# A change to a kernel

A Trainium2 kernel in raw Bass. Each change is traced through the code before it is run; then its result is given, and at the end why.

## The inputs

From the reference program:

~~~python
D_MODEL = 1024
BATCH = 1
SEQ = 128
DEPTH = 2
DEC_BATCH = 1
DEC_SEQ = 1024
PAST_LEN = 128
GRID_W = 64
HEAD_DIM = 64
D_POOL = D_MODEL // 4
D_ATTN = D_MODEL // 2
D_DELTA = D_MODEL // 4
D_MIX = D_POOL + D_ATTN + D_DELTA
POOL_WINDOWS = (2, 4, 8, 16)
N_POOL_GROUPS = 4
POOL_GROUP_DIM = D_POOL // N_POOL_GROUPS
N_Q_HEADS = D_ATTN // HEAD_DIM
N_KV_HEADS = 2
Q_PER_KV = N_Q_HEADS // N_KV_HEADS
D_KV = N_KV_HEADS * HEAD_DIM
N_DELTA_HEADS = D_DELTA // HEAD_DIM
CONV_K = 4
CHUNK = 64
Q_BLOCK = 128
ROPE_THETA = 10000.0
EPS = 1e-6
IN_WIDTHS = (D_POOL, D_POOL, D_ATTN, D_KV, D_KV, D_ATTN, 3 * D_DELTA, 2 * N_DELTA_HEADS, 2 * N_DELTA_HEADS, D_DELTA)
D_IN = sum(IN_WIDTHS)
kernel_name = "hybrid_pool_gqa_deltanet_diffusion_step"
~~~

The reference program's inputs, by name, type and shape:

~~~text
x_prompt: float32 [1, 128, 1024]
x_sample: float32 [1, 1024, 1024]
cache_attn_k: float32 [1, 2, 128, 2, 64]
cache_attn_v: float32 [1, 2, 128, 2, 64]
state_delta: float32 [1, 2, 2, 4, 64, 64]
c: float32 [1, 1024]
c_ctx: float32 [1024]
w_mod: float32 [2, 1024, 3072]
b_mod: float32 [2, 3072]
norm_pre: float32 [2, 1024]
norm_post: float32 [2, 1024]
w_in: float32 [2, 1024, 2832]
w_out: float32 [2, 1024, 1024]
pool_w: float32 [2, 4, 64, 64]
pool_scale: float32 [2, 256]
q_norm: float32 [2, 64]
k_norm: float32 [2, 64]
conv_w: float32 [2, 4, 768]
a_log: float32 [2, 2, 4]
dt_bias: float32 [2, 2, 4]
o_norm: float32 [2, 64]
~~~

## The kernel

This version passes the check below. Parts that the changes do not touch are left out, as marked.

~~~python
from contextlib import ExitStack
import concourse.bass as bass
from concourse import mybir
F32 = mybir.dt.float32
F32R = mybir.dt.float32r
ALU = mybir.AluOpType
ACT = mybir.ActivationFunctionType
AX_X = mybir.AxisListType.X
AX_XY = mybir.AxisListType.XY
P = 128
DEPTH = 2
D = 1024
# ... lines 13 to 47 left out
class Sems:
    def __init__(self, nc, ctx, stage):
        self.nc, self.ctx, self.stage, self.all = nc, ctx, stage, []
    def __call__(self, name):
        s = self.ctx.enter_context(self.nc.semaphore(f"{self.stage}_{name}"))
        self.all.append(s)
# ... lines 54 to 1021 left out
            def _(dve):
                def phase(j, name):
                    t, jj = turn_tile(j), j % 2
                    if name == "gb":
                        dve.wait_ge(gb_in[j % 3], 32 * (j // 3 + 1))
                        if j >= 1:
                            dve.wait_ge(ea_out, 2 * j)
                        for d in range(2):
                            nc.vector.tensor_tensor(mixed(D[d][:]), GB[:, j % 3, d].rearrange("p (h i) -> p h i", i=CHUNK),
                                                    m["cmix"][:, t, 4 * d:4 * d + 4].unsqueeze(2).broadcast_to([P, 4, CHUNK]), ALU.add)
                        dve.drain()
                        for d in range(2):
                            nc.vector.tensor_tensor(mixed(D[d][:]), mixed(D[d][:]),
                                                    local[:, L_NEG + d, :].unsqueeze(1).broadcast_to([P, 4, CHUNK]),
                                                    ALU.add).then_inc(gb_add, 1)
                    elif name == "gram":
                        dve.wait_ge(gram_mm, j + 1)
                        for d in range(2):
                            dve.wait_ge(d_exp, 2 * j + d + 1)
                            nc.vector.tensor_tensor(
                                EA[d][:, j % 3].rearrange("p a x n i -> p a x (n i)"),
                                ps[:, 4:6, 0:2 * P].rearrange("p a (x c) -> p a x c", c=P),
                                D[d][:].rearrange("p a n i -> p a (n i)").unsqueeze(2).broadcast_to([P, 2, 2, P]),
                                ALU.mult).then_inc(ea_out, 1)
                    elif name[0] == "y":
                        i = int(name[1])
                        for d in range(2):
                            dve.wait_ge(y_mm[d], 5 * j + i)
                            x = TR[d][:, jj, 0 if i < 5 else 1]
                            nc.vector.tensor_tensor(x, x, heads(2 + d), ALU.subtract).then_inc(y_out[d], 1)
                            if i < 5:
                                dve.wait_ge(y_out[d], 5 * j + i)
                                nc.vector.transpose(TR[d][:, jj, 1], x).then_inc(r_out[d], 1)
                    elif name in ("t00", "t01"):
                        d = int(name[2])
                        dve.wait_ge(r0_done, 2 * j + d + 1)
                        nc.vector.transpose(TR[d][:, jj, 0], TR[d][:, jj, 1]).then_inc(t0_out, 1)
                    elif name in ("gpq0", "gpq1"):
                        d = int(name[3])
                        dve.wait_ge(gq_out[d], j + 1)
                        dve.wait_ge(diag_done, 2 * j + d + 1)
                        nc.vector.tensor_tensor(gqp(d, t)[:, :, 2], ps[:, 6:8, 2 * P:3 * P].rearrange("p c (n e) -> p c n e", e=HD),
                                                diag[d][:, jj], ALU.add).then_inc(p_out[d], 1)
                delta_order(phase)
                n_out = 0
                for s in range(SCAN + 1):
                    if s < SCAN:
                        for d in range(2):
                            t, c = scan_chunk(s, d)
                            dve.wait_ge(s_mm[d], s + 1)
                            nc.vector.tensor_tensor(S[d][:, S_CTX if s == 1 else s + 1], ps[:, d, 0:P].rearrange("p (n e) -> p n e", e=HD),
                                                    gqp(d, t)[:, c, 1], ALU.add).then_inc(s_done[d], 1)
                    for t in OUTPUTS.get(s, []):
                        b = 2 + 2 * (n_out % 2)
                        dve.wait_ge(o_mm, n_out + 1)
                        o = of[:, t, :].rearrange("p (n a e) -> p a n e", n=2, a=2)
                        nc.vector.tensor_tensor(o, ps[:, b:b + 2, 0:P].rearrange("p a (n e) -> p a n e", e=HD), o,
                                                ALU.add).then_inc(o_out, 1)
                        n_out += 1
                attn["vector"](dve, out)
        sem.all += attn["sems"].all + out["sems"].all
        clear(nc, sem)
LAT_KEYS = N_LAT + P
N_KEYS = LAT_KEYS + N_CTX
KT_LAT, KT_CTX = LAT_KEYS // P, N_KEYS // P - 1
QB = 512
PAIRS = [None] + [(4 * b, g, hp) for b in range(N_LAT // QB) for g in range(NKV) for hp in range(2)]
BASE = [0] + [1 + KT_LAT * i for i in range(len(PAIRS) - 1)]
STEPS_OF = [1] + [KT_LAT] * (len(PAIRS) - 1)
ATTN_STEPS = [(p, kt) for p, n in enumerate(STEPS_OF) for kt in range(n)]
ASKS = [(p, i) for p in range(len(PAIRS)) for i in range(2)]
CALLS = [(0, 0, None), (0, 1, None)] + [(p, i, blk) for p in range(1, len(PAIRS)) for i in range(2) for blk in range(4)]
OUT_BLOCKS = [2, 3, 4, 5, 6, 7, 0, 1]
POOL_ADDS = tuple(range(1, KT_LAT))
EXTRA_GATES = [(k, i) for k in (6, 7, 4, 5) for i in range(3)]
def attention_slots():
    first = [("hi", 0, 0), ("hi", 0, 1), ("hi", 1, 0), ("hi", 1, 1), ("max", 0, 0, None), ("max", 0, 1, None)]
    first += [("max", 1, 0, b) for b in range(4)] + [("max", 1, 1, 0), ("lo", 0, 0), ("max", 1, 1, 1), ("lo", 0, 1), ("max", 1, 1, 2),
                                                     ("lo", 1, 0), ("max", 1, 1, 3), ("lo", 1, 1), ("hi", 2, 0)]
    slots = [[] for _ in range(len(ATTN_STEPS) + KT_LAT)]
# ... lines 1102 to 1111 stand in the diff
    for p, b in enumerate(BASE):
        end = b + STEPS_OF[p] - 1
        at = end + (1 if p == 0 else 3)
        slots[at].append(("sum", p))
        for i in range(4):
            slots[at + (0 if p == 0 else 1) + i].append(("recip", p, i))
        slots[at + 5].append(("norm", p))
        slots[at + 6].append(("gate", p))
    for t in range(NT):
        slots[5 + 2 * t].append(("oscale", t))
        slots[8 + 2 * t].append(("o", t))
    for n, (k, i) in enumerate(EXTRA_GATES):
        slots[23 + 3 * n].append(("gate", k, i))
    slots[1].append(("osum",))
    rank = {"max": 0, "recip": 2, "norm": 3, "gate": 3, "osum": 4, "oscale": 5, "hi": 6, "lo": 7, "sum": 8, "o": 9}
    return first, [sorted(s, key=lambda x: rank[x[0]]) for s in slots]
def attention(nc, io, m, l, ctx, memory, au_out, o_out, state_out_done):
    sem = Sems(nc, ctx, "attn")
    def sb(name, shape, dt=F32):
        return memory.enter_context(nc.sbuf_tensor(f"attn_{name}", shape, dt))
    osq, oss = sb("osq", [P, NT, 256]), sb("oss", [P, 64])[:, 0:NT * 4].rearrange("p (t h) -> p t h", h=4)
    pr, accp, gt = sb("pr", [P, 4, 2, QB]), sb("accp", [P, 2, 2, QB]), sb("gt", [P, 2, QB])
    rc, QL = sb("rc", [P, 2, QB]), sb("QL", [P, 2, 2, QB], F32R)
    khl = sb("khl", [P, KT_CTX + 1, NKV, P])
    qhh, ql, ck = sb("qhh", [P, 4, 4, P]), sb("ql", [P, 4, 4, HD + 2]), sb("ck", [P, NKV * HD])
    KH, KO = sb("KH", [P, NKV, N_KEYS], F32R), sb("KO", [P, NKV, N_KEYS], F32R)
    QH = sb("QH", [P, 3, 2, QB], F32R)
    cvv, onc = sb("cv", [P, NKV * HD]), sb("onc", [P, 1])
    cache_in, on_in, kv_out = sem("cache_in"), sem("on_in"), sem("kv_out")
    ones_done, k_high, k_split, k_turned, k_act, k_copied, q_high = (
        sem(n) for n in ("ones_done", "k_high", "k_split", "k_turned", "k_act", "k_copied", "q_high"))
    turned, turn_copied = sem("turned"), sem("turn_copied")
    o_sq, o_ss, o_root, o_ready = (sem(n) for n in ("o_sq", "o_ss", "o_root", "o_ready"))
    q_split, mx_product, mx_read = sem("q_split"), sem("mx_product"), sem("mx_read")
    st_done, p_done, pv_done = sem("st_done"), sem("p_done"), sem("pv_done")
    pool_added, recip, o_done = sem("pool_added"), sem("recip"), sem("o_done")
    g_in, gated = [sem(f"g_in{i}") for i in range(2)], sem("gated")
    ps, z, br, of = m["ps"], m["z"], m["br"], m["of"]
    first, slots = attention_slots()
    gate_items = [x for s in slots for x in s if x[0] == "gate"]
    steps, last_pair = slots[:len(ATTN_STEPS)], [x for s in slots[len(ATTN_STEPS):] for x in s]
    turn = {}
    for item in first + [x for s in slots for x in s]:
        if item[0] in ("hi", "lo", "sum", "o"):
            turn[item] = len(turn)
    call_number = {c: n for n, c in enumerate(CALLS)}
    early = 10
    pool_adds = {(p, kt): n + 1 for n, (p, kt) in enumerate(
        [(p, kt) for p in range(1, len(PAIRS)) for kt in POOL_ADDS])}
    def groups(p):
        return (0, 1) if p == 0 else (PAIRS[p][1], PAIRS[p][1])
    def key_tile(p, kt):
        return KT_CTX if p == 0 else kt
    def values(p, kt, e):
        k, g = key_tile(p, kt), groups(p)[e]
        if k == KT_CTX - 1:
            return cvv[:, HD * g:HD * g + HD]
        return z[:, CTX if k == KT_CTX else k, 640 + HD * g:640 + HD * g + HD]
    def queries(p, i):
        if p == 0:
            return z[:, CTX, 256 * i:256 * i + 256].rearrange("p (h d) -> p h d", d=HD)
        t0, g, hp = PAIRS[p]
        c0 = 256 * g + P * hp
        return z[:, t0 + 2 * i:t0 + 2 * i + 2, c0:c0 + P].rearrange("p t (h d) -> p h t d", d=HD)
    def blocks(x, p):
        return x if p == 0 else x.rearrange("p (h t) d -> p h t d", t=2)
    def query_columns(x, p, i):
        if p == 0:
            return x[:, i, :]
        return x[:, :, 256 * i:256 * i + 256]
    def turned_columns(rows, p):
        return ps[rows, 7, :] if p == 0 else ps[rows, 7, :].rearrange("p (h c) -> p h c", h=2)
    def call_bank(n):
        return 0 if n < early and n % 2 else 4
    def gate_columns(item):
        if len(item) == 3:
            _, k, i = item
            return k, QB * i, min(QB, T - QB * i)
        t0, g, hp = PAIRS[item[1]]
        return 2 * g + hp, P * t0, QB
# ... lines 1192 to 1218 left out
        for n, item in enumerate(gate_items):
# ... lines 1220 to 1228 left out
    def gpsimd(pool):
        def split(p, i):
            n = ASKS.index((p, i))
            if n >= 4:
                is_turned(pool, "hi", *ASKS[n - 4])
                is_turned(pool, "lo", *ASKS[n - 4])
# ... lines 1235 to 1280 left out
                pool.wait_ge(o_ss, 1)
                nc.gpsimd.tensor_scalar(oss, oss, 1.0 / HD, EPS, ALU.mult, ALU.add)
                pool.drain()
                nc.gpsimd.tensor_tensor(oss, oss, m["mhalf"][:, 0:36].rearrange("p (t h) -> p t h", h=4),
                                        ALU.pow).then_inc(o_root, 1)
            for q in range(2, len(PAIRS)):
                if q >= 3 and n == BASE[q] - 14:
                    split(q, 0)
                if n == max(BASE[q] - 11, 0):
                    split(q, 1)
    def scalar(act, out):
        def copied(what, dst, src, scale=1.0):
            is_turned(act, *what)
            nc.scalar.activation(dst, src, ACT.Copy, scale=scale).then_inc(turn_copied, 1)
        def evict(item):
            if item[0] == "hi":
                _, p, i = item
                copied(item, query_columns(QH[:, p % 3], p, i), turned_columns(slice(0, P), p))
            elif item[0] == "lo":
                _, p, i = item
                r = slice(0, HD + 1)
                copied(item, query_columns(QL[r, p % 2], p, i), turned_columns(r, p))
            elif item[0] == "sum":
                p = item[1]
                if p >= 2:
                    act.wait_ge(o_done, p - 1)
                copied(item, rc[:, p % 2], ps[:, 7, :])
            elif item[0] == "o":
                t = item[1]
                copied(item, br[:, 4:6, t * P:t * P + P], ps[:, 7, 0:256].rearrange("p (b c) -> p b c", c=P), onc[:])
        def exponentials(n):
            for e in range(2):
                act.wait_ge(st_done, 2 * n + e + 1)
                if e == 0 and n >= 4:
                    used_up(act, n - 4)
                nc.scalar.activation(pr[:, n % 4, e], ps[:, e, :], ACT.Exp, scale=HD ** -0.5).then_inc(p_done, 1)
        def key_high(j):
            if j == 4:
                act.wait_ge(cache_in, 32)
            for ks, k in keys_of(j):
                last = nc.scalar.activation(khl[:, ks, :, 0:HD].bitcast(F32R), k, ACT.Copy)
            last.then_inc(k_high, 1)
        def query_high(p, i):
            n = ASKS.index((p, i))
            for e in range(2):
                last = nc.scalar.activation(blocks(qhh[:, n % 4, :, HD * e:HD * e + HD], p).bitcast(F32R), queries(p, i), ACT.Copy)
            last.then_inc(q_high, 1)
        def keys_turned(j):
            act.wait_ge(k_turned, j + 1)
            nc.scalar.activation(KH[:, :, 256 * j:256 * j + 256], ps[:, K_BANKS[j], :].rearrange("p (g c) -> p g c", g=2),
                                 ACT.Copy).then_inc(k_act, 1)
        def keys_copied(j):
            act.wait_ge(k_act, j + 1)
            nc.scalar.activation(KO[0:HD, :, 256 * j:256 * j + 256], KH[0:HD, :, 256 * j:256 * j + 256],
                                 ACT.Copy).then_inc(k_copied, 1)
        for j in range(4):
            key_high(j)
        query_high(0, 0)
        keys_turned(0)
        keys_turned(1)
        query_high(0, 1)
        keys_turned(2)
        keys_turned(3)
        key_high(4)
        query_high(1, 0)
        keys_turned(4)
        evict(("hi", 0, 0))
        query_high(1, 1)
        evict(("hi", 0, 1))
        for j in range(3):
            keys_copied(j)
        evict(("hi", 1, 0))
        for j in range(3, 5):
            keys_copied(j)
        act.wait_ge(on_in, 32)
        evict(("hi", 1, 1))
        act.wait_ge(state_out_done, 32)
        for q in range(4):
            out["grow_copy"](act, q)
        for item in first[4:]:
# ... lines 1361 to 1370 stand in the diff
                out["weights_high"](act, 0)
        out["scalar"](act, lambda: evict(("sum", len(PAIRS) - 1)))
    def turn_start(pe, item):
        if turn[item] >= 1:
            pe.wait_ge(turn_copied, turn[item])
        else:
            pe.wait_ge(k_act, len(K_BANKS))
    def query_turn(pe, p, i):
        n = ASKS.index((p, i))
        turn_start(pe, ("hi", p, i))
        pe.wait_ge(q_split, n + 1)
        for blk in range(4):
            last = nc.tensor.transpose(ps[:, 7, P * blk:P * blk + P], qhh[:, n % 4, blk, :], m["ident"])
        last.then_inc(turned, 1)
    def key_turn(pe, j):
        pe.wait_ge(k_split, j + 1)
        if j >= 2:
            pe.wait_ge(k_act, j - 1)
        for g in range(NKV):
            for i in range(2):
                c = 256 * g + P * i
                last = nc.tensor.transpose(ps[:, K_BANKS[j], c:c + P], khl[:, 2 * j + i, g, :], m["ident"])
        last.then_inc(k_turned, 1)
    def turns(pe, s):
        if s in KEY_TURNS:
            key_turn(pe, KEY_TURNS.index(s))
        if s in QUERY_TURNS:
            query_turn(pe, *ASKS[QUERY_TURNS.index(s)])
    def tensor(pe, out):
        def work(item):
            if item[0] == "hi":
                query_turn(pe, *item[1:])
            elif item[0] == "lo":
                _, p, i = item
                n = ASKS.index((p, i))
                turn_start(pe, item)
                pe.wait_ge(mx_read, call_number[p, i, None if p == 0 else 3] + 1)
                for blk in range(4):
                    last = nc.tensor.transpose(ps[0:HD + 1, 7, P * blk:P * blk + P], ql[:, n % 4, blk, 0:HD + 1], m["ident"])
                last.then_inc(turned, 1)
            elif item[0] == "max":
                _, p, i, blk = item
                n, g = call_number[p, i, blk], i if p == 0 else PAIRS[p][1]
                bank = call_bank(n)
                is_turn_copied(pe, "hi", p, i)
                if n < 2:
                    pe.wait_ge(o_out, NT)
                else:
                    pe.wait_ge(mx_read, n - 1 if n < early else n)
                if p == 0:
                    for h in range(Q_PER_KV):
                        last = nc.tensor.matmul(ps[:, bank, P * h:P * h + P], QH[:, 0, g, P * h:P * h + P],
                                                KH[:, g, LAT_KEYS:N_KEYS], start=True, stop=True)
                else:
                    col = 256 * i + P * (blk % 2)
                    for c in range(3):
                        last = nc.tensor.matmul(ps[:, bank + c, 0:GRP], QH[:, p % 3, blk // 2, col:col + P],
                                                KH[:, g, GRP * c:GRP * c + GRP], start=True, stop=True)
                last.then_inc(mx_product, 1)
            elif item[0] == "sum":
                p = item[1]
                turn_start(pe, item)
                if p == 0:
                    pe.wait_ge(p_done, 2)
                elif p == len(PAIRS) - 1:
                    pe.wait_ge(p_done, 2 * len(ATTN_STEPS))
                    pe.wait_ge(pool_added, pool_adds[p, KT_LAT - 2])
                else:
                    pe.wait_ge(pool_added, pool_adds[p, KT_LAT - 1])
                parts = [pr[:, 0]] if p == 0 else [accp[:, p % 2]]
                if p == len(PAIRS) - 1:
                    parts = [pr[:, (len(ATTN_STEPS) - 1) % 4], accp[:, p % 2]]
                for n, src in enumerate(parts):
                    for e in range(2):
                        last = nc.tensor.matmul(ps[HD * e:HD * e + HD, 7, :], m["ones"][:, 0:HD], src[:, e], start=(n == 0),
                                                stop=(n == len(parts) - 1))
                last.then_inc(turned, 1)
            elif item[0] == "o":
                t = item[1]
                turn_start(pe, item)
                pe.wait_ge(o_ready, t + 1)
                for b in range(2):
                    last = nc.tensor.transpose(ps[:, 7, P * b:P * b + P], of[:, t, P * b:P * b + P], m["ident"])
                last.then_inc(turned, 1)
        def scores(n):
            p, kt = ATTN_STEPS[n]
            k = key_tile(p, kt)
            ks = slice(P * k, P * k + P)
            if n == 0:
                pe.wait_ge(mx_read, early)
                pe.wait_ge(ones_done, 1)
                pe.wait_ge(k_copied, len(K_BANKS))
            if kt == 0:
                is_turn_copied(pe, "lo", p, 1)
            for e in range(2):
                if n >= 1:
                    pe.wait_ge(p_done, 2 * (n - 1) + e + 1)
                g = groups(p)[e]
                nc.tensor.matmul(ps[:, e, :], KH[:, g, ks], QH[:, p % 3, e, :], start=True, stop=False)
                nc.tensor.matmul(ps[:, e, :], KO[0:HD + 1, g, ks], QL[0:HD + 1, p % 2, e, :],
                                 start=False, stop=True).then_inc(st_done, 1)
        def weighted_values(n):
            p, kt = ATTN_STEPS[n]
            if kt == 0 and p >= 2:
                pe.wait_ge(o_done, p - 1)
            pe.wait_ge(p_done, 2 * n + 2)
            for e in range(2):
                nc.tensor.matmul(ps[HD * e:HD * e + HD, 2 + p % 2, :], values(p, kt, e), pr[:, n % 4, e],
                                 start=(kt == 0), stop=(kt == STEPS_OF[p] - 1)).then_inc(pv_done, 1)
        for item in first[4:-1]:
            work(item)
            if item[:3] == ("max", 1, 0):
                out["spread_rows"](pe, item[3])
        pe.wait_ge(cache_in, 32)
# ... lines 1485 to 1494 stand in the diff
        def maximum(p, i, blk):
            n, a = call_number[p, i, blk], ASKS.index((p, i))
            bank = call_bank(n)
            if blk in (None, 0):
                dve.wait_ge(q_split, a + 1)
            dve.wait_ge(mx_product, n + 1)
            if p == 0:
                nc.vector.tensor_reduce(ql[:, a % 4, :, HD], ps[:, bank, :].rearrange("p (h c) -> p h c", c=P), AX_X,
                                        ALU.max).then_inc(mx_read, 1)
            else:
                nc.vector.tensor_reduce(ql[:, a % 4, blk, HD:HD + 1], ps[:, bank:bank + 3, 0:GRP], AX_XY,
                                        ALU.max).then_inc(mx_read, 1)
        def work(item):
            if item[0] == "max":
                maximum(*item[1:])
            elif item[0] == "recip":
                _, p, i = item
                is_turn_copied(dve, "sum", p)
                x = rc[:, p % 2, P * i:P * i + P]
                nc.vector.reciprocal(x, x).then_inc(recip, 1)
            elif item[0] == "norm":
                p = item[1]
                dve.wait_ge(recip, 4 * p + 4)
                dve.wait_ge(pv_done, 2 * (BASE[p] + STEPS_OF[p]))
                acc, r = ps[:, 2 + p % 2, :], rc[:, p % 2]
                if p:
                    t0, g, hp = PAIRS[p]
                    nc.vector.tensor_tensor(br[:, 2 * g + hp, P * t0:P * t0 + QB], acc, r, ALU.mult).then_inc(o_done, 1)
                else:
                    for g in range(2):
                        rows = slice(HD * g, HD * g + HD)
                        for par in range(2):
                            a, b = (x[rows].rearrange("p (n a c) -> p a n c", a=2, c=P)[:, par] for x in (acc, r))
                            last = nc.vector.tensor_tensor(br[HD * par:HD * par + HD, 2 * g:2 * g + 2, P * CTX:P * CTX + P],
                                                           a, b, ALU.mult)
                    last.then_inc(o_done, 1)
            elif item[0] == "gate":
                n = gate_items.index(item)
                dve.wait_ge(g_in[n % 2], 16 * (n // 2 + 1))
                if item == ("gate", 0):
                    dve.wait_ge(o_done, 1)
                    x, g = br[:, 0:4, P * CTX:P * CTX + P], gt[:, n % 2].rearrange("p (e c) -> p e c", c=P)
                else:
                    k, c0, w = gate_columns(item)
                    if len(item) == 2:
                        dve.wait_ge(o_done, item[1] + 1)
                    elif k in (4, 5):
                        is_turn_copied(dve, "o", min(CTX, (c0 + w - 1) // P))
                    x = (br[:, k] if k < 6 else m["pbr"][:, k - 6])[:, c0:c0 + w]
                    g = gt[:, n % 2, 0:w]
                nc.vector.tensor_tensor(x, x, g, ALU.mult).then_inc(gated, 1)
            elif item[0] == "osum":
                dve.wait_ge(o_sq, 1)
                nc.vector.tensor_reduce(oss, osq[:].rearrange("p t (h d) -> p t h d", d=HD), AX_X,
                                        ALU.add).then_inc(o_ss, 1)
            elif item[0] == "oscale":
                t = item[1]
                dve.wait_ge(o_root, 1)
                o = of[:, t].rearrange("p (h d) -> p h d", d=HD)
                nc.vector.tensor_tensor(o, o, oss[:, t].unsqueeze(2).broadcast_to([P, 4, HD]), ALU.mult).then_inc(o_ready, 1)
        for item in first[4:]:
            work(item)
        def normalize_last():
            for item in last_pair:
                work(item)
        for n, items in enumerate(steps):
            for item in items:
                work(item)
            if n in FIRST_COLUMNS:
                out["branches_low"](dve, FIRST_COLUMNS.index(n))
            if n == FIRST_WEIGHTS:
                out["weights_low"](dve, 0)
        out["vector"](dve, normalize_last)
    def first_columns_gated(eng):
        eng.wait_ge(gated, max(gate_items.index(("gate", 4)), gate_items.index(("gate", 5, 2))) + 1)
    def all_but_last_gated(eng):
        eng.wait_ge(gated, len(gate_items) - 1)
    def all_gated(eng):
        eng.wait_ge(gated, len(gate_items))
    def queries_turned(eng):
        is_turned(eng, "lo", len(PAIRS) - 1, 1)
# ... lines 1576 to 1837 left out
def shape_constants():
# ... lines 1839 to 1846 left out
    for d in range(2):
        for n in range(LEVELS):
            s = 2 ** n
            a, b = (j, i) if d == 0 else (i, j)
            local.append((a // (2 * s) == b // (2 * s)) & (a % (2 * s) < s) & (b % (2 * s) >= s))
# ... lines 1852 to 1865 left out
def kernel(x_prompt, x_sample, cache_attn_k, cache_attn_v, state_delta, c, c_ctx, w_mod, b_mod, norm_pre, norm_post,
# ... lines 1867 to 1887 left out
    io = {n: nc.dram_tensor(f"in_{n}", v.shape, mybir.dt.from_np(v.dtype), kind="ExternalInput").ap() for n, v in arrays.items()}
    outs = {"y": (DEPTH, T, D), "new_k": (DEPTH, P, NKV * HD), "new_v": (DEPTH, P, NKV * HD),
            "new_state": (DEPTH, 2 * NDH * HD, HD)}
    for n, shape in outs.items():
# ... lines 1892 to 1895 left out
    r = run_bass_kernel_spmd(nc, [{f"in_{n}": np.ascontiguousarray(v) for n, v in arrays.items()}], core_ids=[0]).results[0]
# ... lines 1897 to 1900 left out
~~~

## The check

Each version is built for the chip and then run in the instruction-level simulator with its race detector on. The run must end, and the outputs must be finite and agree with the reference within bounds. A version can fail by a data race, a semaphore race, a deadlock, NaN or inf, wrong values, a read of memory that it has not written, or a refusal by the build. The simulator fills memory that was never written with NaN and refuses most reads of bytes that still belong to an earlier tile.

## Change 1, to the kernel above

~~~diff
--- before.py
+++ after.py
@@ -1102,10 +1102,10 @@
     for p in range(2, len(PAIRS)):
         b = BASE[p]
         for i in range(4):
-            slots[max(b - 11 + i, 0)].append(("max", p, 0, i))
-            slots[b - 7 + i].append(("max", p, 1, i))
+            slots[b - 11 + i + (p == 2)].append(("max", p, 0, i))
+            slots[b - 7 + i + (p == 2)].append(("max", p, 1, i))
         slots[b - 8].append(("hi", p, 1))
-        slots[b - 6].append(("lo", p, 0))
+        slots[b - 6 + (p == 2)].append(("lo", p, 0))
         slots[b - 2].append(("lo", p, 1))
         if p >= 3:
             slots[b - 12].append(("hi", p, 0))
@@ -1361,10 +1361,10 @@
             evict(item)
         exponentials(0)
         for n, items in enumerate(steps):
+            for item in items:
+                evict(item)
             if n + 1 < len(ATTN_STEPS):
                 exponentials(n + 1)
-            for item in items:
-                evict(item)
             if n in FIRST_COLUMNS:
                 out["branches_high"](act, FIRST_COLUMNS.index(n))
             if n == FIRST_WEIGHTS:
@@ -1485,10 +1485,10 @@
         scores(0)
         work(first[-1])
         for n, items in enumerate(steps):
+            for item in items:
+                work(item)
             if n + 1 < len(ATTN_STEPS):
                 scores(n + 1)
-            for item in items:
-                work(item)
             weighted_values(n)
         out["tensor"](pe, lambda: work(("sum", len(PAIRS) - 1)))
     def vector(dve, out):
~~~

### Trace

1. Hunks in order.
   - Hunk 1, slot tables: for p=2 the ("max",2,0,i), ("max",2,1,i) and ("lo",2,0) items move one slot later where not clamped, and the clamp goes. Touches `slots`, the derived `turn` numbers, PSUM banks 4-6 and 7, `ql`, `QL`, `mx_product`, `mx_read`, `turned`, `turn_copied`.
   - Hunk 2, ACT loop: `evict(item)` of step n now precedes `exponentials(n + 1)`. Touches `QH`, `QL`, `rc`, `br`, `pr`, `turn_copied`, `p_done`.
   - Hunk 3, PE loop: `work(item)` of step n now precedes `scores(n + 1)`. Touches banks 0-1, 4-6, 7, and `st_done`, `mx_product`, `turned`.

2. Numbers: N_LAT=1024 gives KT_LAT=9, nine pairs, BASE=0,1,10,19,...,64 and 73 steps. For p=2, b=10, the max(2,0,i) slots were 0,0,1,2 and become 0,1,2,3. The max(2,1,i) slots were 3..6 and become 4..7. lo(2,0) moves from 4 to 5; hi(2,1) stays at 2 and lo(2,1) at 8. For p=3 the slots are 8..11 and 12..15. Without the clamp the smallest index is 0, so nothing wraps negative.

3. Does call order still match `CALLS`? Pair 2 ends at slot 7 and pair 3 starts at slot 8. For calls from 10 on, `pe.wait_ge(mx_read, ... n)` therefore asks for the immediately preceding call. Each need precedes its use.

4. Does `turn` stay consistent? It is rebuilt from the same sorted slots, and both PE and ACT walk them: sum0 at 1, hi(2,1) at 2, lo(2,0) at 5, hi(3,0) at 7, then lo(2,1) and o(0) at 8. `turn_start` waits for the previous copy, so bank 7 has one PE writer or one ACT reader at a time.

5. Can PE and ACT block each other? At step n PE issues items n, which may wait for ACT copies of earlier turns. ACT makes those in items n or earlier, before exp(n+1). exp(n+1) waits for scores(n+1), which PE issues after items n. First trip: ACT has evicted hi(2,0) before `exponentials(0)`; PE issued it after scores(0), then max(2,0,0) waits for that copy. This closes without exp(1).

6. Does any PE item n now need p_done of step n+1? sum0, slot 1, needs `p_done, 2`. sum p sits at end+3 and needs the pool add for end, three steps back. The final sum stays outside the loop. hi(2,1) at slot 2 needs split(2,1), at pool n=0; hi(3,0) at 7 needs split at n=5; hi(3,1) at 11 needs n=8. None reaches n+1.

7. Cycles through DVE: PE max in slot n+1 needs DVE past the max of slot n. DVE slot 1 does max, recip(0,0), osum; recip needs sum0's copy, available before exp(2). norm0 is at 6; norm1 at 17 precedes weighted_values(19), which waits o_done 2. o(0) at 8 needs oscale at 5. The pool step numbers of o_sq and o_root are left out; of the DVE work that oscale(0) blocks, PE first needs the slot 6 read, at slot 7, with p_done through step 7 reachable. A plausible early pool position leaves room.

8. ACT formerly had waited for st_done of n+1 before evicting; are overwrites still ordered? hi(p,0) at b-12 overwrites QH of p-3, last scored at b-19, and ACT has waited through exp(b-12). lo(p,0) at b-6 overwrites QL of p-2, last scored at b-10; again covered. For p=2, pair 0 ended at step 0 and lo is at slot 5.

9. pr: sum0 reads `pr[:, 0]` from PE. exp(4) rewrites it after ACT evicted sum0 at slot 1, which waited for its turn. `used_up` is left out but its argument is unchanged. rc is guarded by `o_done, p - 1`.

10. PSUM: calls from 10 on use bank 4 up to 6, scores banks 0-1, values 2-3, turns 7. scores(0) still waits `mx_read, early`, so early bank 0 calls are read. No new bank overlap between max and scores appears when swapped.

11. Tail: n=72 runs items and no scores; norm7 at 71 and gate7 at 72 are within steps, and sum8 at 75 is in the last list. The last extra gate is at slot 56; it needs nothing from after PE items 56. Branch hooks stay after both groups on ACT.

12. No fault emerges. The riskiest access is ACT's earlier copy into QL/QH, closed by `act.wait_ge(st_done, 2 * n + e + 1)` of steps already run. The residual risk is a pool wait in unprinted lines. The forecast is a pass.

Verdict before the run: it passes the check (chance of passing: 87 in 100).

### Result

The version passed the check. It also gave the right result on a Trainium2 chip.

## Why change 1 passed

A near version deadlocked:

~~~text
DeadlockException: Deadlock detected!
simulate(): machine quiescent with 10 timeline(s) still parked — deadlock:
  Core 0: PE waits for ACT, ACT waits for PE.
  The program has branches, so an instruction said to be still to come may never run.
  Core 0: PE is stuck at I-8074 (EventSemaphore, just before kernel.py:1453): attn_turn_copied (Sem214) is 13 and must be >= 14. ACT I-9921 (Activation, kernel.py:1294) adds 1 on each pass of its loop, and ACT is stuck in that loop at I-10016; 53 more instructions would add to it.
[cut]
~~~

From that version to this one:

~~~diff
--- before.py
+++ after.py
@@ -1362,8 +1362,8 @@
         exponentials(0)
         for n, items in enumerate(steps):
+            for item in items:
+                evict(item)
             if n + 1 < len(ATTN_STEPS):
                 exponentials(n + 1)
-            for item in items:
-                evict(item)
             if n in FIRST_COLUMNS:
                 out["branches_high"](act, FIRST_COLUMNS.index(n))
~~~

The place to look at is slot 8, the first slot of the loop that holds two turns of bank 7: `("lo", 2, 1)` and `("o", 0)`. Counting `turn` from the printed tables gives 13 for the first and 14 for the second. So `pe.wait_ge(turn_copied, turn[item])` for `o` asks for 14 copies, the last being the copy of `("lo", 2, 1)` made by the ACT loop in that same slot. PE now issues its step 8 items before `scores(9)`.

In this version ACT runs `for item in items: evict(item)` ahead of `exponentials(n + 1)`, so that copy needs nothing from `scores(9)`. `o` gets its 14, and PE goes on to the scores.

The near version kept `exponentials(n + 1)` first on ACT. There ACT would wait at `act.wait_ge(st_done, 2 * n + e + 1)` for `scores(9)`, while PE waited for the copy that comes after it. The message says `attn_turn_copied` "is 13 and must be >= 14" and that PE waits for ACT and ACT for PE. That fits slot 8. The message does not print the semaphore on which ACT waits, so `st_done` is likely. The rule comes from the code: two in-order instruction streams must not each wait for what the other issues later.

The trace in hindsight. The forecast was right. Step 5 decided it: "ACT makes those in items n or earlier, before exp(n+1)", together with scores(n+1) following items n on PE. Step 4 had put `lo(2,1)` and `o(0)` in slot 8, but no step ran that double turn through the cycle, though it is the place where the near version stopped. Step 7 rested on a guess, "A plausible early pool position leaves room", because the lines for `o_sq` are left out. Step 9 relied on the unprinted `used_up`. The pass settles the doubt of steps 7 and 12 about pool waits blocking the queues in the simulator, and the correct chip run shows no hang there either.

To carry over. When one engine's per-step work is moved ahead of the next step's scores, check that its partner's loop is moved the same way. Run by hand a slot with two turns of one bank, where the second waits for a copy made in the same step.
